# A change to a kernel

A Trainium2 kernel in raw Bass. Each change is traced through the code before it is run; then its result is given, and at the end why.

## The inputs

From the reference program:

~~~python
D_MODEL = 1024
BATCH = 1
SEQ = 512
DEPTH = 2
HEAD_DIM = 64
ROPE_THETA = 10000.0
NORM_EPS = 1e-6
BLOCK = 128
A_HEADS = 6
IDX_HEADS = 8
IDX_DIM = 64
TOPK_MAX = 256
B_GROUPS = ((128, 1), (512, 4), (2048, 16))
B_HEADS_PER_GROUP = 4
B_HEADS = B_HEADS_PER_GROUP * len(B_GROUPS)
C_HEADS = 8
C_KV_HEADS = 2
C_WINDOW = 128
N_BRANCHES = 3
D_FF = 4 * D_MODEL
IN_WIDTHS = (A_HEADS * HEAD_DIM, HEAD_DIM, HEAD_DIM,
             IDX_HEADS * IDX_DIM, IDX_DIM, IDX_HEADS,
             B_HEADS * HEAD_DIM, B_HEADS * HEAD_DIM, B_HEADS * HEAD_DIM,
             C_HEADS * HEAD_DIM, C_KV_HEADS * HEAD_DIM, C_KV_HEADS * HEAD_DIM,
             N_BRANCHES * D_MODEL)
IN_WIDTH = sum(IN_WIDTHS)
CTX_LEN = 256
GRID_W = 64
FOURIER_WIDTH = D_MODEL // 4
N_FOURIER_HEADS = 4
FOURIER_HEAD_DIM = FOURIER_WIDTH // N_FOURIER_HEADS
V_HEAD_DIM = 64
QK_NOPE_DIM = 64
QK_ROPE_DIM = 32
QK_HEAD_DIM = QK_NOPE_DIM + QK_ROPE_DIM
MLA_WIDTH = N_MLA_HEADS * V_HEAD_DIM
N_MOD = 6
def setup_inputs(seed=0):
    out = dict(first_inputs(seed))
    for name, value in second_inputs(seed + 1).items():
        if name != "x":
            out[name + "_2"] = value
    return out
def setup_inputs(seed=0):
    import zlib
    import numpy as np
    out = dict(_drawn_inputs(seed))
    spreads = {}
    factors = {'idx_k_norm': 3.43,
     'sinks': 8.0,
     'ctx_2': 3.958,
     'g_mix_2': 8.0,
     'b_fourier_2': 8.0,
     'g_q_a_2': 8.0,
     'g_kv_a_2': 8.0,
     'g_ffn_2': 6.681,
     'b_dw_2': 6.765,
     'g_final_2': 2.822}
    for name, (base, spread) in spreads.items():
        noise = np.random.default_rng([zlib.crc32(name.encode()), seed]).standard_normal(out[name].shape)
        drawn = base * np.exp(spread * noise) if base else spread * noise
        out[name] = __import__('jax').numpy.asarray(drawn.astype(out[name].dtype))
    for name, factor in factors.items():
        out[name] = (out[name] * factor).astype(out[name].dtype)
    return out
~~~

## The kernel

This version passes the check below. Parts that the changes do not touch are left out, as marked.

~~~python
from contextlib import ExitStack
import numpy as np
import concourse.bass as bass
from concourse import mybir
P = 128
F32 = mybir.dt.float32
F32R = mybir.dt.float32r
I32 = mybir.dt.int32
ACT = mybir.ActivationFunctionType
ALU = mybir.AluOpType
AX = mybir.AxisListType
D = 1024
# ... lines 13 to 15 left out
DEPTH = 2
HD = 64
# ... lines 18 to 36 left out
SL_A, SL_B, SL_BV, SL_C, SL_ADA, SL_MERGE, SL_WO, SL_MLP, SLABS1 = 0, 5, 11, 14, 18, 42, 62, 66, 98
ADA_SLABS = SL_MERGE - SL_ADA
# ... lines 39 to 48 left out
NORMS1 = 2
# ... lines 50 to 55 left out
def shape_constants():
# ... lines 57 to 66 left out
    half = HD // 2
    inv = (np.float32(10000.0) ** (-np.arange(half, dtype=np.float32) / np.float32(half))).astype(np.float32)
    inv = np.tile(inv, 4)[:, None]
    sign = np.where((np.arange(P) // half) % 2 == 0, -1.0, 1.0).astype(np.float32)[:, None]
# ... lines 71 to 84 left out
SLAB_BASE2 = DEPTH * SLABS1
SLABS_ALL = DEPTH * (SLABS1 + SLABS2)
# ... lines 87 to 99 left out
def slab2(l, c, i=0, step=0):
    return slab_of(SLAB_BASE2 + l * SLABS2 + c, 0, 0, i, step)
def pieces(l, both=None):
    lat, con = (0, T, 0), (1, TC, T)
    return (lat, con) if (l == 0 if both is None else both) else (lat,)
def win_steps(l):
# ... lines 106 to 108 left out
    for side, n, c0 in pieces(l, True):
        out.append(("norm", f"mix{l}{side}", KT, n, c0))
        if side == 0:
            out.append(("slab", 0))
        out += [("tile", c, side, n, c0) for c in order[0] if side == 0 or both(c)]
    out += [("split", 0), ("slab", 1)]
    out += [("tile", c, side, n, c0) for side, n, c0 in pieces(l, True) for c in order[1] if side == 0 or both(c)]
    out += [("split", 1)]
    for side, n, c0 in pieces(l):
        out.append(("norm", f"q{l}{side}", 3, n, c0))
        if side == 0:
            out.append(("slab", 2))
        out += [("tile", c, side, n, c0) for c in order[2]]
    out.append(("split", 2))
    for side, n, c0 in pieces(l, True):
        out.append(("norm", f"kv{l}{side}", 1, n, c0))
        if side == 0:
            out.append(("slab", 3))
        out.append(("tile", 6, side, n, c0))
    out.append(("split", 3))
    numbered = []
    for step in out:
# ... lines 131 to 137 left out
def norms2():
    k, n, out = (DEPTH * NORMS1 + 1) * KT, DEPTH * NORMS1 + 1, {}
# ... lines 140 to 196 left out
def two_stacks(nc, io, out):
    m, s = Names(), Names()
    with ExitStack() as ctx:
        at = 16512
        m.hT, at = place(nc, at, "hT", [P, KT, T])
        m.wst, at = place(nc, at, "wst", [P, 2, SLAB])
        m.whi, at = place(nc, at, "whi", [P, 2, SLAB], F32R)
        m.wlo, at = place(nc, at, "wlo", [P, 2, SLAB], F32R)
# ... lines 205 to 330 left out
        s.hi_ready, s.lo_ready = sem("hi_ready"), sem("lo_ready")
# ... lines 332 to 387 left out
        def hold(engine, sem, value):
            engine.wait_ge(sem, value)
            engine.sem_inc(s.held, 1)
        @block.sync
        def _(sp):
            sp.dma_start(m.sm1[:, :], io["small_1"]).then_inc(s.gain_in, 16)
            sp.dma_start(m.wst[:, 0, :], io["weights"][0]).then_inc(s.loaded[0], 16)
            for k in range(0, KT, 2):
                sp.dma_start(m.hT[:, k:k + 2, :], io["x_t"][:, k:k + 2, :]).then_inc(s.h_in[k // 2], 16)
            sp.dma_start(m.wst[:, 1, :], io["weights"][1]).then_inc(s.loaded[1], 16)
# ... lines 398 to 400 left out
            with sp.Fori(1, SLABS_ALL // 2) as i:
                for slot in range(2):
                    sp.wait_ge(s.hi_ready, 2 * i + slot + 1)
                    sp.wait_ge(s.lo_ready, 2 * i + slot + 1)
                    sp.dma_start(m.wst[:, slot, :],
                                 io["weights"][bass.ds(2 * i + slot, 1)].rearrange("a p n -> p (a n)")
                                 ).then_inc(s.loaded[slot], 16)
            sp.wait_ge(s.final_ready, 1)
            sp.dma_start(out, m.hT[:, :, :]).then_inc(s.out_done, 16)
            sp.wait_ge(s.out_done, 16)
        @block.gpsimd
        def _(pool):
            def stage(item, parity, g, tile_ap, row0, qb):
                if g == 0:
                    pool.wait_ge(s.s_done, item + 1)
                return nc.gpsimd.tensor_copy(
                    m.qs[row0:row0 + HD, parity, g, :],
# ... lines 418 to 427 stand in the diff
                        for par in range(2):
                            item = item0 + IT_IDX + (qb - 1) * IDX_HEADS + 2 * i + par
                            stage(item, par, 0, pick(m.IQ, i), par * HD, qb).then_inc(s.q_staged, 1)
                for qb in range(QB):
                    with pool.Fori(0, A_HEADS // 2) as i:
                        for par in range(2):
                            item = item0 + IT_A + qb * A_HEADS + 2 * i + par
                            stage(item, par, 0, pick(m.AQ, i), par * HD, qb).then_inc(s.q_staged, 1)
                for qb in range(QB):
                    with pool.Fori(0, B_HPG // 2) as i:
                        for par in range(2):
                            item = item0 + IT_B + qb * B_HPG + 2 * i + par
                            for g in range(3):
                                last = stage(item, par, g, pick(m.BQK, 2 * g + i), par * HD, qb)
                            last.then_inc(s.q_staged, 1)
                for qb in range(QB):
                    with pool.Fori(0, C_HEADS // 2) as i:
# ... lines 445 to 450 stand in the diff
                    for n, (qb, j, side) in enumerate(items2(l)):
                        item = item_base2(l) + len(items2(l)) * hg + n
                        hold(pool, s.s2_done, item + 1)
                        c = side * T + qb * P
                        nc.gpsimd.tensor_copy(m.qs2[0:QH, n % 2, :], m.Q4[0:QH, j, c:c + P]).then_inc(s.q2_staged, 1)
        @block.tensor
        def _(pe):
            def slab_split(slab):
                pe.wait_ge(s.hi_ready, slab + 3)
                pe.wait_ge(s.lo_ready, slab + 3)
            def columns_tile(bank, slot, kts, col, rh, rl, k0=0, late=()):
                for n, k in enumerate(kts):
                    for k_late, sem_, value in late:
                        if k == k_late:
                            pe.wait_ge(sem_, value)
                    w_hi = m.whi[:, slot, k * 256 + col:k * 256 + col + P]
                    w_lo = m.wlo[:, slot, k * 256 + col:k * 256 + col + P]
# ... lines 468 to 472 left out
            def tokens_tile(bank, slot, block_, col, n):
                for k in range(KT):
                    x_hi = m.xh[:, k, block_ * P:(block_ + 1) * P]
                    x_lo = m.xl[:, k, block_ * P:(block_ + 1) * P]
                    w_hi = m.whi[:, slot, k * 256 + col:k * 256 + col + n]
                    w_lo = m.wlo[:, slot, k * 256 + col:k * 256 + col + n]
# ... lines 479 to 547 left out
            pe.sem_inc(s.sq_used, 2)
            pe.sem_inc(s.s_done, 2)
            pe.sem_inc(s.t_done, 2)
            pe.sem_inc(s.pv_done, 2)
            for l in range(DEPTH):
                slab0, tile0, free0 = l * SLABS1, l * TILES1, l * FREES1
# ... lines 554 to 558 left out
                for sl in range(5):
                    slab_split(slab0 + SL_A + sl)
                    for t in range(1 if sl == 4 else 2):
                        bank_free(v)
                        late = [(k, s.x_ready, l * NORMS1 * KT + k + 1) for k in range(KT)] if v == FR_A else ()
                        done(columns_tile(v % 4, (SL_A + sl) % 2, range(KT), t * P, m.xh, m.xl, late=late))
                        if v == (3 if l == 0 else 0):
                            if l == 0:
                                pe.wait_ge(s.consts_in, 16)
                            norm_sums(l * NORMS1)
# ... lines 569 to 577 left out
                with pe.Fori(0, 3) as i:
                    for sl in range(2):
                        slab_split(slab0 + SL_B + 2 * i + sl)
                        for t in range(2):
                            bank_free(FR_B + 4 * i + 2 * sl + t)
                            done(columns_tile((FR_B + 2 * sl + t) % 4, (SL_B + sl) % 2, range(KT), t * P,
# ... lines 584 to 592 left out
                for sl in range(3):
                    slab_split(slab0 + SL_BV + sl)
                    for b in range(QB):
                        v = FR_BV + 4 * sl + b
                        bank_free(v)
                        done(tokens_tile(v % 4, (SL_BV + sl) % 2, b, 0, 256))
                for sl in range(2):
                    slab_split(slab0 + SL_C + sl)
                    for t in range(2):
                        v = FR_C + 2 * sl + t
                        bank_free(v)
                        done(columns_tile(v % 4, (SL_C + sl) % 2, range(KT), t * P, m.xh, m.xl))
                slab_split(slab0 + SL_C + 2)
                v = FR_C + 4
                bank_free(v)
                done(columns_tile(v % 4, (SL_C + 2) % 2, range(KT), 0, m.xh, m.xl))
                slab_split(slab0 + SL_C + 3)
                v = FR_C + 5
                bank_free(v)
                done(columns_tile(v % 4, (SL_C + 3) % 2, range(KT), 0, m.xh, m.xl))
# ... lines 613 to 629 left out
                def rows_of(i, slot):
                    pe.wait_ge(s.loaded[slot], 16 * ((l * SLABS1 + SL_ADA) // 2 + i + 1))
                    for k in range(KT):
                        last = pe.matmul(ps[5 + slot][0:2, 0:256], m.cs[:, k, :], m.wst[:, slot, k * 256:(k + 1) * 256],
# ... lines 634 to 655 left out
                for n, g in enumerate(groups):
                    def item(i, par, g=g, before=groups[n - 1], after=(groups + [None])[n + 1], n=n):
# ... lines 658 to 661 left out
                        elif after is not None:
# ... lines 663 to 687 left out
                with pe.Fori(0, 2) as jp:
                    for half in range(2):
                        for g in range(3):
                            c = SL_MERGE + 5 * half + g
                            slab_split(slab0 + c + 10 * jp)
                            for t in range(2):
                                u = 6 * half + 2 * g + t
                                pe.wait_ge(s.gate_free, l * 24 + 12 * jp + u + 1)
                                done(columns_tile(4 + u % 4, c % 2, range(KT), t * P, m.xh, m.xl))
                        c = SL_MERGE + 5 * half + 3
                        pe.wait_ge(s.ol_ready, (l + 1) * 9)
                        slab_split(slab0 + c + 10 * jp)
                        for b, (kts, k0) in enumerate((((0, 1, 2), 0), ((3, 4), 0), ((0, 1, 2, 3), 5))):
                            if b == 2:
                                c += 1
                                slab_split(slab0 + c + 10 * jp)
                            for t in range(2):
                                v = FR_MERGE + 6 * half + 2 * b + t
                                bank_free(v + 12 * jp)
                                done(columns_tile(v % 4, c % 2, kts, t * P, m.oh, m.ol, k0))
                hold(pe, s.m_ready, (l + 1) * KT - 2)
                with pe.Fori(0, 2) as i:
                    for sl in range(2):
                        slab_split(slab0 + SL_WO + 2 * i + sl)
                        for t in range(2):
                            v = FR_WO + 2 * sl + t
                            bank_free(v + 4 * i)
                            done(columns_tile(v % 4, (SL_WO + sl) % 2, range(KT), t * P, m.mh, m.ml,
                                              late=[(KT - 2, s.m_ready, (l + 1) * KT)] if t == 0 else ()))
                def up(q, i):
                    for sl in range(2):
                        slab_split(slab0 + SL_MLP + 8 * q + 2 * i + sl)
                        for t in range(2):
                            first = isinstance(q, int) and q == i == sl == t == 0
                            late = [(k, s.x_ready, (l * NORMS1 + 1) * KT + k + 1) for k in range(KT)] if first else ()
                            v = FR_MLP + 2 * sl + t
                            bank_free(v + 16 * q + 4 * i)
                            done(columns_tile(v % 4, (SL_MLP + sl) % 2, range(KT), t * P, m.xh, m.xl, late=late))
                            if first:
                                norm_sums(l * NORMS1 + 1)
                def down(q):
                    with pe.Fori(0, 2) as i:
                        for sl in range(2):
                            pe.wait_ge(s.acc_free, free0 + FR_MLP + 16 * q + 7 + 4)
                            late = [(KT - 1, s.acc_free, free0 + FR_MLP + 16 * q + 8 + 4)]
                            slab_split(slab0 + SL_MLP + 8 * q + 4 + 2 * i + sl)
                            for t in range(2):
                                v = FR_MLP + 8 + 2 * sl + t
                                bank_free(v + 16 * q + 4 * i)
                                done(columns_tile(v % 4, (SL_MLP + sl) % 2, range(KT), t * P, m.uh, m.ul,
# ... lines 738 to 745 left out
            norm_sums(DEPTH * NORMS1)
# ... lines 747 to 751 left out
            def columns2(bank, slot, kts, col, step, rh, rl, n, k0=0, late=()):
                for a, k in enumerate(kts):
# ... lines 754 to 756 left out
                    w_hi = m.whi[:, slot, k * step + col:k * step + col + P]
                    w_lo = m.wlo[:, slot, k * step + col:k * step + col + P]
# ... lines 759 to 777 left out
            pe.sem_inc(s.s2_done, 2)
            pe.sem_inc(s.t2_done, 2)
            pe.sem_inc(s.pv2_done, 2)
            for l in range(DEPTH):
# ... lines 782 to 787 left out
                for step in win_steps(l):
                    if step[0] == "slab":
# ... lines 790 to 801 left out
                with pe.Fori(0, 3) as hg:
# ... lines 803 to 818 left out
                    for blk in range(6):
                        b = bank2(tile, per * hg)
                        o = ps[b][:, 0:HG * VH]
                        wv = [w[:, slot, 0:512].rearrange("p (h d) -> p h d", h=HG)[:, :, VH:2 * VH]
                              for w in (m.whi, m.wlo)]
# ... lines 824 to 955 left out
        def _(act):
            def split(slab, slot, turn, tiles):
                act.wait_ge(s.loaded[slot], 16 * (turn + 1))
                if tiles is not None:
                    act.wait_ge(s.acc_ready, tiles)
                act.activation(m.whi[:, slot, :], m.wst[:, slot, :], ACT.Copy).then_inc(s.hi_ready, 1)
            def swap_halves(rope, tile_count, src, rows=P):
                if tile_count is not None:
# ... lines 964 to 1001 left out
            def mlp_slab(l, c, q, i):
                return l * SLABS1 + c + 8 * q + 2 * i, c % 2, l * (SLABS1 // 2) + c // 2 + 4 * q + i
            act.sem_inc(s.hi_ready, 2)
            act.sem_inc(s.of_ready, 2)
            act.sem_inc(s.t_copied, 2)
            act.sem_inc(s.r_ready, 2)
            act.sem_inc(s.t2_tail, 1)
            act.sem_inc(s.mh_ready, 1)
            split(0, 0, 0, None)
# ... lines 1011 to 1015 left out
            split(1, 1, 0, None)
# ... lines 1017 to 1024 left out
            for l in range(DEPTH):
                tile0, rope0, free0 = l * TILES1, l * ROPES1, l * FREES1
                def next_split(c, tiles, i=0, step=0):
                    split(*slab_of(c + 2, l, SLABS1, i, step), tile0 + tiles)
                norm(l * NORMS1)
                r = RP_A
                for sl, tiles, count in ((0, (0, 1), 2), (1, (2, 3), 4), (2, (4, 5), 6), (3, (6, 7), 8), (4, (), 9)):
# ... lines 1032 to 1034 left out
                    next_split(SL_A + sl, count)
                with act.Fori(0, 3) as i:
                    for sl in range(2):
# ... lines 1038 to 1041 left out
                        next_split(SL_B + sl, TL_B + 2 * sl + 2 + 4 * i, i, 2)
# ... lines 1043 to 1046 left out
                for sl in range(3):
                    next_split(SL_BV + sl, TL_BV + 4 * sl + 4)
                for t in range(4):
                    r = RP_C + t
                    swap_halves((rope0 + r, r % 2), tile0 + TL_C + t + 1, ps[(FR_C + t) % 4])
                    if t % 2:
                        next_split(SL_C + t // 2, TL_C + t + 1)
# ... lines 1054 to 1063 left out
                with act.Fori(0, ADA_SLABS // 2) as i:
                    for slot in range(2):
                        act.wait_ge(s.ada_used, l * ADA_SLABS + 2 * i + slot + 1)
                        act.sem_inc(s.hi_ready, 1)
                        act.sem_inc(s.lo_ready, 1)
                        act.activation(m.rows[0:2, slot, :], ps[5 + slot][0:2, 0:256], ACT.Copy
                                       ).then_inc(s.row_copied, 1)
                for sl in range(2):
                    split(*slab_of(SL_MERGE + sl, l, SLABS1), tile0 + TL_C + 9)
# ... lines 1073 to 1094 left out
                with act.Fori(0, 2) as jp:
                    for half in range(2):
                        t0 = TL_MERGE + 12 * half
                        for g in range(3):
                            for t in range(2):
                                u = 6 * half + 2 * g + t
                                act.wait_ge(s.gate_free, l * 24 + 12 * jp + u + 5)
                                act.activation(m.sg[:, 2 * g + t, :], m.sg[:, 2 * g + t, :], ACT.Sigmoid
                                               ).then_inc(s.sig_ready, 1)
                            next_split(SL_MERGE + 5 * half + g, t0 + 2 * g + 2 + 24 * jp, jp, 10)
                        next_split(SL_MERGE + 5 * half + 3, t0 + 10 + 24 * jp, jp, 10)
                        next_split(SL_MERGE + 5 * half + 4, t0 + 12 + 24 * jp, jp, 10)
                        for t in range(2):
                            act.wait_ge(s.mt_ready, l * 8 + 4 * jp + 2 * half + t + 2)
                            act.activation(m.mh[:, bass.ds(4 * jp + 2 * half + t, 1), :].rearrange("p a n -> p (a n)"),
                                           m.mt[:, t, :], ACT.Copy).then_inc(s.mh_ready, 1)
                for sl in range(4):
# ... lines 1112 to 1115 left out
                    next_split(SL_WO + sl, TL_WO + 2 * sl + 2)
                norm(l * NORMS1 + 1)
                for q in range(4):
                    with act.Fori(0, 2) as i:
                        for sl in range(2):
# ... lines 1121 to 1125 left out
                            split(*mlp_slab(l, SL_MLP + sl + 2, q, i), tile0 + TL_MLP + 2 * sl + 2 + 16 * q + 4 * i)
                    for sl in range(4):
# ... lines 1128 to 1133 left out
                        split(*slab_of(SL_MLP + 8 * q + 4 + sl + 2, l, SLABS1), tiles)
            norm(DEPTH * NORMS1)
# ... lines 1136 to 1139 left out
            def heads2(name, kt, n, dst, shift=None):
                k0 = NORMS2[name][0]
                for k in range(kt):
                    act.wait_ge(s.xn_ready, k0 + k + 1 - X_OFF)
                    src = m.xn2[:, (k0 + k) % 2, 0:n]
                    if shift is None:
# ... lines 1146 to 1151 left out
            act.wait_ge(s.sq_ready, (DEPTH * NORMS1 + 1) * KT)
# ... lines 1153 to 1156 left out
            act.sem_inc(s.exp2_ready, 2)
            act.sem_inc(s.ot2_copied, 2)
            act.sem_inc(s.ab_copied, 2)
            for l in range(DEPTH):
# ... lines 1161 to 1163 left out
                def next2(c, tiles, i=0, step=0):
                    if l == DEPTH - 1 and isinstance(i, int) and c + 2 >= SLABS2:
                        return
                    split(*slab2(l, c + 2, i, step), tiles)
                act.wait_ge(s.mod_ready, l + 1)
                t = tl["win"]
                for step in win_steps(l):
                    if step[0] == "tile":
                        t = step[1] + 1
                    elif step[0] == "split":
# ... lines 1174 to 1288 left out
        def _(dve):
            STT, TT, TS = nc.vector.scalar_tensor_tensor, nc.vector.tensor_tensor, nc.vector.tensor_scalar
            def split(slab, slot):
                dve.wait_ge(s.hi_ready, slab + 3)
                TT(m.wlo[:, slot, :], m.wst[:, slot, :], m.whi[:, slot, :].bitcast(F32), ALU.subtract
                   ).then_inc(s.lo_ready, 1)
            def rotate(rope, src, dests, cos, sin, rows=P, frees=None):
                dve.drain()
                dve.wait_ge(s.swap_ready, rope[0] + 1)
                xs = m.xs[0:rows, rope[1], :]
                ins = TT(m.xc[0:rows, :], src[0:rows, :], cos[0:rows, :], ALU.mult)
                if frees:
                    ins.then_inc(s.acc_free, frees)
                TT(xs, xs, sin[0:rows, :], ALU.mult)
                dve.drain()
                for r0, r1, dst in dests:
                    ins = TT(dst, m.xc[r0:r1, :], m.xs[r0:r1, rope[1], :], ALU.add)
                ins.then_inc(s.rope_done, 1)
            def col(buf, i):
                return buf[:, bass.ds(i, 1), :].rearrange("p a n -> p (a n)")
            def squares(h):
                dve.drain()
# ... lines 1311 to 1320 stand in the diff
                nc.vector.reciprocal(m.rstd[:, :], m.rstd[:, :])
                dve.drain()
            def tail(n, k, gain):
                dve.wait_ge(s.xh_ready, n * KT + k + 1)
                STT(m.xl[:, k, :], m.hT[:, k, :], m.sm1[:, gain + k:gain + k + 1], m.xh[:, k, :].bitcast(F32),
                    ALU.mult, ALU.subtract).then_inc(s.x_ready, 1)
            def attention(item0, soft0, pairs, segs, width, parts, normalize_before, sink=None):
                def item(i, par):
                    n = soft0 + 2 * i + par
                    dve.wait_ge(s.t_done, n + 1)
                    least = -TAKEN
                    nmax = m.nmax[:, par:par + 1]
                    hold(dve, s.s_done, item0 + 2 * i + par + 3)
                    if sink is not None:
                        least = m.S[:, par, width - 1:width]
                        nc.vector.tensor_copy(least, sink(par, i))
# ... lines 1337 to 1345 left out
                    if parts:
                        dve.sem_inc(s.max_ready, 1)
                    else:
                        ins.then_inc(s.max_ready, 1)
                        dve.drain()
                    dve.sem_inc(s.s_free, 1)
                for par in range(2):
                    item(0, par)
                normalize_before()
                with dve.Fori(1, pairs) as i:
                    for par in range(2):
                        item(i, par)
            def normalize(group, soft_end, heads, dst):
                dve.wait_ge(s.pv_done, soft_end + 2)
                nc.vector.reciprocal(m.rden[:, 0:heads], m.den[:, group % 2, 0:heads])
                dve.drain()
                TT(dst.rearrange("p (h d) -> p h d", d=HD),
# ... lines 1363 to 1369 stand in the diff
            dve.sem_inc(s.s_free, 2)
            dve.sem_inc(s.part_free, 3)
            dve.sem_inc(s.r_used, 2)
            dve.sem_inc(s.mt_ready, 1)
            dve.sem_inc(s.t2_copied, 1)
# ... lines 1375 to 1387 stand in the diff
            c2 = float(np.float32(np.round((TWO_PI - c1) * 2 ** 19) / 2 ** 19))
            c3 = float(np.float32(TWO_PI - c1 - c2))
            nc.vector.tensor_copy(m.ang[:, :], m.posi[:, :])
            dve.drain()
            TS(m.ang[:, :], m.ang[:, :], inv, None, ALU.mult)
            for which, dst in ((0, m.red), (1, m.ang)):
                dve.drain()
                TS(m.turns[:, :], m.ang[:, :], 1.0 / TWO_PI, 0.25 if which == 0 else 0.0, ALU.mult, ALU.add)
                dve.drain()
                TS(m.turns[:, :], m.turns[:, :], ROUND, -ROUND, ALU.add, ALU.add)
                dve.drain()
                STT(dst[:, :], m.turns[:, :], -c1, m.ang[:, :], ALU.mult, ALU.add)
                dve.drain()
                STT(dst[:, :], m.turns[:, :], -c2, dst[:, :], ALU.mult, ALU.add)
                dve.drain()
# ... lines 1403 to 1406 left out
                    dve.drain()
                TS(dst[:, :], dst[:, :], 3.1415925, -3.1415925, ALU.min, ALU.max).then_inc(s.angles, 1)
            TS(m.nsink[:, :], m.sm1[:, 42:58], -1.0, None, ALU.mult)
            dve.wait_ge(s.h_squared, KT)
            half = KT // 2
            while half > 1:
                TT(m.BQK[:, 0:half, :], m.BQK[:, 0:half, :], m.BQK[:, half:2 * half, :], ALU.add)
                dve.drain()
                half //= 2
            TT(m.sq[:, 1, :], m.BQK[:, 0, :], m.BQK[:, 1, :], ALU.add)
            dve.wait_ge(s.tables, 2)
            TS(m.sinT[:, :], m.sinT[:, :], sign, None, ALU.mult)
            dve.drain()
            for l in range(DEPTH):
                slab0, tile0, rope0 = l * SLABS1, l * TILES1, l * ROPES1
# ... lines 1422 to 1429 stand in the diff
                for sl in range(5):
                    if sl < 4:
                        for t in range(2):
                            tile = r
                            src = ps[(FR_A + tile) % 4]
                            if tile < 3:
                                dst = whole(m.AQ[:, tile, :])
                            elif tile == 3:
                                dst = [(0, HD, m.AK[0:HD, :]), (0, HD, m.AK[HD:P, :])]
                            else:
                                dst = whole(m.IQ[:, tile - 4, :])
                            if tile == 3:
                                dve.wait_ge(s.swap_ready, rope0 + r + 1)
                                TT(m.vT[HD:P, 0, :], src[HD:P, :], m.rstd[HD:P, :], ALU.mult)
                            rotate((rope0 + r, r % 2), src, dst, m.cosR, m.sinR, frees=1)
                            r += 1
                    if sl == 4:
                        dve.wait_ge(s.acc_ready, tile0 + 9)
                        TT(m.vT[HD:P, 1, :], ps[(FR_A + 8) % 4][HD:P, :], m.rstd[HD:P, :], ALU.mult
                           ).then_inc(s.vt_ready, 1)
                        TT(m.ikraw[0:HD, :], ps[(FR_A + 8) % 4][0:HD, :], m.rstd[0:HD, :], ALU.mult
                           ).then_inc(s.acc_free, 1)
                        dve.drain()
                        TT(m.iknorm[0:HD, :], m.ikraw[0:HD, :], m.ikraw[0:HD, :], ALU.mult).then_inc(s.ik_sq, 1)
                        dve.wait_ge(s.acc_ready, tile0 + 17)
                        turned = ps[(FR_A + 9) % 4][:, :].rearrange("p (j b d) -> p j b d", j=2, b=QB)
# ... lines 1456 to 1469 stand in the diff
                nc.vector.reciprocal(m.rik[0:HD, :], m.rik[0:HD, :])
                dve.drain()
                STT(m.iknorm[0:HD, :], m.ikraw[0:HD, :], m.sm1[0:HD, 40 + l:41 + l], m.rik[0:HD, :],
                    ALU.mult, ALU.mult).then_inc(s.ik_norm, 1)
                rotate((rope0 + RP_IK, RP_IK % 2), m.iknorm, [(0, HD, m.IK[0:HD, :]), (0, HD, m.IK[HD:P, :])],
                       m.cosT, m.sinT, HD)
                dve.wait_ge(s.rtok_done, l + 1)
                nc.vector.tensor_copy(m.rtok[:, :], ps[5][:, 0:QB])
                dve.drain()
                for sl in range(3):
                    for b in range(QB):
                        t = 4 * sl + b
# ... lines 1482 to 1493 stand in the diff
                dve.wait_ge(s.vt_ready, 2 * l + 2)
                dve.sem_inc(s.acc_free, 1)
                dve.wait_ge(s.acc_ready, tile0 + TL_C + 9)
                nc.vector.tensor_copy(m.VC[:, :, :].rearrange("p b n -> p (b n)"), ps[(FR_C + 6) % 4][:, :]
                                      ).then_inc(s.acc_free, 3)
                offs = {1: 0, 2: 256, 3: 640}
                dve.wait_ge(s.masks_in, 16)
                for qb in range(1, QB):
                    n = (qb + 1) * P
                    acc = m.MA[:, offs[qb]:offs[qb] + n]
                    nc.vector.tensor_copy(acc, m.masks[:, M_CAUSAL + 512 - n:M_CAUSAL + 512])
                    with dve.Fori(0, IDX_HEADS // 2) as i:
                        for par in range(2):
                            dve.drain()
                            dve.wait_ge(s.r_ready, l * IT_A + IT_IDX + (qb - 1) * IDX_HEADS + 2 * i + par + 3)
                            STT(acc, m.R[:, par, 0:n], m.IW[:, qb, bass.ds(2 * i + par, 1)], acc,
                                ALU.mult, ALU.add).then_inc(s.r_used, 1)
                for qb in range(1, QB):
                    n = (qb + 1) * P
                    acc = m.MA[:, offs[qb]:offs[qb] + n]
                    dve.drain()
                    with dve.Fori(0, TOPK // 8) as _i:
                        nc.vector.max(m.top8[:, :], acc)
                        dve.drain()
                        nc.vector.match_replace(acc, m.top8[:, :], acc, TAKEN)
                        dve.drain()
                    TS(acc, acc, 0.5 * TAKEN, NEG, ALU.is_gt, ALU.mult)
# ... lines 1521 to 1528 stand in the diff
                        n = (qb + 1) * P
                        near = P if qb == 0 else 2 * P
                        mk = lambda base, size, w: m.masks[:, base + size - w:base + size]
                        it0, sx0, heads, dst = ((IT_A, SX_A, A_HEADS, m.OA), (IT_B, SX_B, B_HPG, m.OB),
                                                (IT_C, SX_C, C_HEADS, m.OC))[branch]
                        sink, width = None, n
                        if branch == 0:
                            mask = mk(M_CAUSAL, 512, n) if qb == 0 else m.MA[:, offs[qb]:offs[qb] + n]
                            segs = lambda par: [(par, 0, n, mask)]
                        elif branch == 1:
                            width = near + 2 * n
                            segs = lambda par: [(0, 0, near, mk(M_B0, 256, near)), (1, near, n, mk(M_B1, 512, n)),
                                                (2, near + n, n, mk(M_B2, 512, n))]
                        else:
                            width = near + 1
                            segs = lambda par: [(par, 0, near, mk(M_C, 256, near))]
                            sink = lambda par, i: m.nsink[:, bass.ds(l * 8 + 4 * par + i, 1)]
                        before = (lambda args=last_group: normalize(*args)) if last_group else (lambda: None)
                        soft0 = l * SOFTS1 + sx0 + qb * heads
                        attention(l * ITEMS1 + it0 + qb * heads, soft0, heads // 2, segs, width, branch == 1, before,
                                  sink)
                        last_group = (branch * QB + qb, soft0 + heads, heads, dst[:, qb, :])
                normalize(*last_group)
                for j in range(9):
                    dve.wait_ge(s.oh_ready, l * 9 + j + 1)
                    TT(m.ol[:, j, :], m.of[:, j % 2, :], m.oh[:, j, :].bitcast(F32), ALU.subtract
                       ).then_inc(s.ol_ready, 1)
                with dve.Fori(0, 2) as jp:
                    for half in range(2):
                        for g in range(3):
                            for t in range(2):
                                u = 6 * half + 2 * g + t
# ... lines 1561 to 1567 stand in the diff
                                dve.drain()
                                dve.wait_ge(s.acc_ready, tile0 + TL_MERGE + 12 * half + 6 + 2 * b + t + 1 + 24 * jp)
                                if b == 0 and t == 0:
                                    dve.wait_ge(s.sig_ready, l * 24 + 12 * jp + 6 * half + 6)
                                if b == 0:
                                    dve.wait_ge(s.mh_ready, l * 8 + 4 * jp + 2 * half + 1)
                                    TT(m.mt[:, t, :], ps[v % 4][:, :], m.sg[:, t, :], ALU.mult).then_inc(s.acc_free, 1)
                                    continue
                                TT(m.mtmp[:, :], ps[v % 4][:, :], m.sg[:, 2 * b + t, :], ALU.mult
                                   ).then_inc(s.acc_free, 1)
                                dve.drain()
# ... lines 1579 to 1587 stand in the diff
                            TT(col(m.ml, k), m.mt[:, t, :], col(m.mh, k).bitcast(F32), ALU.subtract
                               ).then_inc(s.m_ready, 1)
                dve.drain()
                nc.vector.memset(m.sq[:, 1, :], 0.0)
                for sl in range(4):
                    for t in range(2):
                        j = 2 * sl + t
                        dve.wait_ge(s.acc_ready, tile0 + TL_WO + j + 1)
# ... lines 1596 to 1605 stand in the diff
                            for t in range(2):
                                n = l * 32 + 8 * q + 4 * i + 2 * sl + t
                                dve.wait_ge(s.acc_ready, tile0 + TL_MLP + 16 * q + 4 * i + 2 * sl + t + 1)
                                STT(m.ur[:, t, :], ps[(FR_MLP + 2 * sl + t) % 4][:, :], 0.0, m.rstd[:, :],
                                    ALU.max, ALU.mult).then_inc(s.relu_ready, 1)
                                dve.drain()
                                TT(m.us[:, t, :], m.ur[:, t, :], m.ur[:, t, :], ALU.mult)
                                dve.drain()
                                dve.wait_ge(s.uh_ready, n + 1)
# ... lines 1615 to 1621 stand in the diff
                    for sl in range(4):
                        for t in range(2):
                            j = 2 * sl + t
                            dve.wait_ge(s.acc_ready, tile0 + TL_MLP + 8 + 16 * q + j + 1)
                            h = m.hT[:, j, :]
                            TT(h, h, ps[(FR_MLP + j) % 4][:, :], ALU.add).then_inc(s.acc_free, 1)
                            if q == 3:
# ... lines 1629 to 1635 stand in the diff
            for k in range(KT):
                STT(m.hT[:, k, :], m.hT[:, k, :], m.sm1[:, 32 + k:33 + k], m.rstd[:, :], ALU.mult, ALU.mult)
            dve.drain()
            def norm2(name, kt, n, src, gain, shift=None, dst=None, width=D):
                k0, n0 = NORMS2[name]
                if summed(name):
                    dve.drain()
                    dve.sem_inc(s.sq_ready, kt)
                while later:
                    split(*later.pop())
                for k in range(0 if summed(name) else kt):
                    dve.wait_ge(s.sq_used, k0 + k + 1)
                    h = src(k)
                    TT(m.sq2[:, (k0 + k) % 2, 0:n], h, h, ALU.mult).then_inc(s.sq_ready, 1)
                dve.wait_ge(s.sq_used, k0 + kt + 2)
# ... lines 1651 to 1657 left out
                for k in range(kt):
                    if dst is None:
# ... lines 1660 to 1662 left out
                        normed(0)
                    if k + 1 < kt:
                        if k:
                            dve.wait_ge(s.x_ready, k0 + k - X_OFF)
                        normed(k + 1)
                    head, tail = dst
                    xn = m.xn2[:, (k0 + k) % 2, 0:n]
                    dve.wait_ge(s.xh_ready, k0 + k + 1 - X_OFF)
                    if shift is None:
                        last = TT(tail(k), xn, head(k).bitcast(F32), ALU.subtract)
                    else:
                        last = STT(tail(k), xn, shift(k), head(k).bitcast(F32), ALU.add, ALU.subtract)
                    last.then_inc(s.x_ready, 1)
                return last
            def x_pair(side):
                a, b = (m.xch, m.xcl) if side else (m.xh, m.xl)
                return (lambda k: a[:, k, :]), (lambda k: b[:, k, :])
            dve.sem_inc(s.o2_ready, 2)
            dve.wait_ge(s.sm2_in, 16)
            later = []
            for l in range(DEPTH):
                tl = tiles2(l)
                lat_con = pieces(l)
                ns = len(lat_con)
                def next2(c, i=0, step=0):
                    if l == DEPTH - 1 and isinstance(i, int) and c + 2 >= SLABS2:
                        return
                    number, slot, _ = slab2(l, c + 2, i, step)
                    if c in (S2_FOUR + 5, SLABS2 - 1):
                        later.append((number, slot))
                    else:
                        split(number, slot)
                def ready(tile):
                    dve.wait_ge(s.acc_ready, tile + 1)
                mod = m.mod[:, :, :, :].rearrange("p a k s -> p (a k s)")
                TT(mod, m.mods[:, l, :], m.sm2[:, C2["b_ada"] + 96 * l:C2["b_ada"] + 96 * (l + 1)], ALU.add)
# ... lines 1699 to 1711 left out
                for step in win_steps(l):
                    if step[0] == "split":
# ... lines 1714 to 1730 left out
                    elif step[0] == "tile":
# ... lines 1732 to 1744 left out
                        else:
                            nc.vector.tensor_copy(m.krr[64:96, 0, T:TA], bank[64:96, 0:n]).then_inc(s.acc_free, 1)
                            dve.drain()
                            dve.sem_inc(s.kr_ready, 1)
# ... lines 1749 to 1812 left out
                for j in range(6):
                    for side, w, _ in lat_con:
                        head, tail = x_pair(side)
                        dve.wait_ge(s.oth_ready, at_ + 1)
                        TT(tail(2 + j), m.ot2[:, n % 2, 0:w], head(2 + j).bitcast(F32), ALU.subtract
# ... lines 1818 to 1821 left out
                for side, w, c0 in lat_con:
                    for c in range(2):
                        dve.wait_ge(s.f2h_ready, f + 1)
                        TT(m.f2l[:, c, c0:c0 + w], m.f2[:, c, 0:w], m.f2h[:, c, c0:c0 + w].bitcast(F32), ALU.subtract
# ... lines 1826 to 1828 left out
                for c in range(2):
                    bf = m.sm2[:, C2["b_f"] + 2 * l + c:C2["b_f"] + 2 * l + c + 1]
                    for side, n, _ in lat_con:
                        head, tail = x_pair(side)
                        dve.wait_ge(s.oth_ready, at_ + 1)
                        STT(tail(c), ps[t % 4][:, 0:n], bf, head(c).bitcast(F32), ALU.add, ALU.subtract
# ... lines 1835 to 1839 left out
                dve.sem_inc(s.mixed, 2 * ns)
# ... lines 1841 to 1863 left out
                for c, (pair0, pairs, first) in enumerate(FFN_CHUNKS):
                    with dve.Fori(0, pairs // 2) as i:
                        for sl in range(2):
                            for side, n, c0 in lat_con:
# ... lines 1868 to 1885 left out
                                TT(m.gl[:, bass.ds(u, 1), c0:c0 + n].rearrange("p a n -> p (a n)"), m.gu[:, 0:n],
                                   m.gh[:, bass.ds(u, 1), c0:c0 + n].rearrange("p a n -> p (a n)").bitcast(F32),
                                   ALU.subtract).then_inc(s.gl_ready, 1)
# ... lines 1889 to 1997 left out
~~~

## The check

Each version is built for the chip and then run in the instruction-level simulator with its race detector on. The run must end, and the outputs must be finite and agree with the reference within bounds. A version can fail by a data race, a semaphore race, a deadlock, NaN or inf, wrong values, a read of memory that it has not written, or a refusal by the build. The simulator fills memory that was never written with NaN and refuses most reads of bytes that still belong to an earlier tile.

## Change 1, to the kernel above

~~~diff
--- before.py
+++ after.py
@@ -418,10 +418,18 @@
                     tile_ap[row0:row0 + HD, qb * P:(qb + 1) * P])
             def pick(buf, i):
                 return buf[:, bass.ds(i, 1), :].rearrange("p a n -> p (a n)")
+            def split(slab, slot):
+                pool.wait_ge(s.hi_ready, slab + 3)
+                nc.gpsimd.tensor_tensor(m.wlo[:, slot, :], m.wst[:, slot, :], m.whi[:, slot, :].bitcast(F32),
+                                        ALU.subtract).then_inc(s.lo_ready, 1)
+            pool.sem_inc(s.lo_ready, 2)
             nc.gpsimd.memset(m.qs[:, :, :, :], 0.0)
             pool.drain()
             for l in range(DEPTH):
                 item0 = l * ITEMS1
+                for c in range(SL_ADA):
+                    split(l * SLABS1 + c, c % 2)
+                pool.drain()
                 hold(pool, s.rope_done, l * ROPES1 + ROPES1 + 2)
                 for qb in range(1, QB):
                     with pool.Fori(0, IDX_HEADS // 2) as i:
@@ -445,6 +453,12 @@
                         for par in range(2):
                             item = item0 + IT_C + qb * C_HEADS + 2 * i + par
                             stage(item, par, 0, pick(m.CQ, i), par * HD, qb).then_inc(s.q_staged, 1)
+                pool.drain()
+                for c in range(SL_MERGE, SLABS1):
+                    split(l * SLABS1 + c, c % 2)
+            for c in range(2):
+                split(SLAB_BASE2 + c, c % 2)
+            pool.drain()
             for l in range(DEPTH):
                 with pool.Fori(0, 3) as hg:
                     hold(pool, s.acc_free, tiles2(l)["hg"] - FREE_OFF + (24 if l == 0 else 20) * (hg + 1) + 4)
@@ -1311,10 +1325,8 @@
                 TT(m.sq[:, 0, :], h, h, ALU.mult)
                 dve.drain()
                 TT(m.sq[:, 1, :], m.sq[:, 1, :], m.sq[:, 0, :], ALU.add)
-            def stats(n, split_between=None):
+            def stats(n):
                 dve.sem_inc(s.sq_ready, KT)
-                if split_between is not None:
-                    split(*split_between)
                 dve.wait_ge(s.sq_used, (n + 1) * KT + 2)
                 TS(m.rstd[:, :], ps[4][:, :], 1.0 / D, EPS, ALU.mult, ALU.add).then_inc(s.var_ready, 1)
                 dve.wait_ge(s.std_ready, n + 1)
@@ -1363,7 +1375,6 @@
                    ps[6 + group % 2][:, 0:heads * HD].rearrange("p (h d) -> p h d", d=HD),
                    m.rden[:, 0:heads].unsqueeze(2).broadcast_to([P, heads, HD]), ALU.mult).then_inc(s.o_ready, 1)
                 dve.drain()
-            dve.sem_inc(s.lo_ready, 2)
             dve.sem_inc(s.acc_free, 4)
             dve.sem_inc(s.rope_done, 2)
             dve.sem_inc(s.o_ready, 2)
@@ -1375,13 +1386,11 @@
             dve.sem_inc(s.gu_ready, 1)
             dve.sem_inc(s.gate_free, 4)
             dve.sem_inc(s.xn_ready, DEPTH * NORMS1 * KT)
-            split(0, 0)
             dve.wait_ge(s.gain_in, 16)
             for k in range(KT):
                 if k % 2 == 0:
                     dve.wait_ge(s.h_in[k // 2], 16)
                 tail(0, k, 0)
-            split(1, 1)
             dve.wait_ge(s.pos_in, 16)
             dve.wait_ge(s.consts_in, 16)
             c1 = 6.28125
@@ -1422,8 +1431,6 @@
                 stats(l * NORMS1)
                 TT(m.cosR[:, :], m.cosT[:, :], m.rstd[:, :], ALU.mult)
                 TT(m.sinR[:, :], m.sinT[:, :], m.rstd[:, :], ALU.mult).then_inc(s.rstd_ready, 1)
-                def next_split(c, i=0, step=0):
-                    split(slab0 + c + 2 + i * step, c % 2)
                 def whole(ap):
                     return [(0, P, ap)]
                 r = RP_A
@@ -1456,14 +1463,12 @@
                         nc.vector.tensor_copy(m.VA[:, :, :], turned[:, 0, :, :])
                         TS(m.IW[:, :, :], turned[:, 1, :, 0:IDX_HEADS], float(np.float32(IDX_HEADS ** -0.5)), None,
                            ALU.mult).then_inc(s.acc_free, 8)
-                    next_split(SL_A + sl)
                 with dve.Fori(0, 3) as i:
                     for sl in range(2):
                         for t in range(2):
                             j = 2 * sl + t
                             rotate((rope0 + RP_B + 4 * i + j, (RP_B + j) % 2), ps[(FR_B + j) % 4],
                                    whole(col(m.BQK, 4 * i + j)), m.cosR, m.sinR, frees=1)
-                        next_split(SL_B + sl, i, 2)
                 dve.wait_ge(s.ik_stat, l + 1)
                 TS(m.rik[0:HD, :], ps[4][0:HD, :], 1.0 / HD, EPS, ALU.mult, ALU.add).then_inc(s.ik_var, 1)
                 dve.wait_ge(s.ik_std, l + 1)
@@ -1482,12 +1487,9 @@
                         dve.wait_ge(s.acc_ready, tile0 + TL_BV + t + 1)
                         TS(m.VB[:, b, sl * 256:(sl + 1) * 256], ps[(FR_BV + t) % 4][:, 0:256], m.rtok[:, b:b + 1], None,
                            ALU.mult).then_inc(s.acc_free, 1)
-                    next_split(SL_BV + sl)
                 for t in range(4):
                     r = RP_C + t
                     rotate((rope0 + r, r % 2), ps[(FR_C + t) % 4], whole(m.CQ[:, t, :]), m.cosR, m.sinR, frees=1)
-                    if t % 2:
-                        next_split(SL_C + t // 2)
                 rotate((rope0 + RP_C + 4, (RP_C + 4) % 2), ps[(FR_C + 4) % 4], whole(m.CK[:, :]), m.cosR, m.sinR, frees=1)
                 dve.wait_ge(s.acc_ready, tile0 + TL_C + 6)
                 TT(m.vT[:, 0, :], ps[(FR_C + 5) % 4][:, :], m.rstd[:, :], ALU.mult).then_inc(s.vt_ready, 1)
@@ -1521,8 +1523,6 @@
                 hold(dve, s.ada_turned, (l + 1) * ADA_SLABS)
                 nc.vector.tensor_copy(m.mods[:, bass.ds(l, 1), :].rearrange("p a n -> p (a n)"),
                                       ps[7][:, 0:6 * KT * 2])
-                for sl in range(2):
-                    split(slab0 + SL_MERGE + sl, sl)
                 last_group = None
                 for branch in range(3):
                     for qb in range(QB):
@@ -1561,7 +1561,6 @@
                                 dve.wait_ge(s.acc_ready, tile0 + TL_MERGE + 12 * half + 2 * g + t + 1 + 24 * jp)
                                 TT(m.sg[:, 2 * g + t, :], ps[4 + u % 4][:, :], m.rstd[:, :], ALU.mult
                                    ).then_inc(s.gate_free, 1)
-                            next_split(SL_MERGE + 5 * half + g, jp, 10)
                         for b in range(3):
                             for t in range(2):
                                 v = FR_MERGE + 6 * half + 2 * b + t
@@ -1579,9 +1578,6 @@
                                 ins = TT(m.mt[:, t, :], m.mt[:, t, :], m.mtmp[:, :], ALU.add)
                                 if b == 2:
                                     ins.then_inc(s.mt_ready, 1)
-                            if b == 1:
-                                next_split(SL_MERGE + 5 * half + 3, jp, 10)
-                        next_split(SL_MERGE + 5 * half + 4, jp, 10)
                         for t in range(2):
                             k = 4 * jp + 2 * half + t
                             dve.wait_ge(s.mh_ready, l * 8 + k + 2)
@@ -1596,10 +1592,8 @@
                         TT(m.hT[:, j, :], m.hT[:, j, :], ps[(FR_WO + j) % 4][:, :], ALU.add).then_inc(s.acc_free, 1)
                         squares(m.hT[:, j, :])
                         tail(l * NORMS1 + 1, j, 16 + 8 * l)
-                    if sl < 3:
-                        next_split(SL_WO + sl)
-                dve.drain()
-                stats(l * NORMS1 + 1, (slab0 + SL_WO + 3 + 2, (SL_WO + 3) % 2))
+                dve.drain()
+                stats(l * NORMS1 + 1)
                 for q in range(4):
                     with dve.Fori(0, 2) as i:
                         for sl in range(2):
@@ -1615,7 +1609,6 @@
                                 k = 4 * i + 2 * sl + t
                                 TT(col(m.ul, k), m.us[:, t, :], col(m.uh, k).bitcast(F32), ALU.subtract
                                    ).then_inc(s.acc_free, 1)
-                            next_split(SL_MLP + sl, 8 * q + 2 * i, 1)
                     if q == 3:
                         dve.drain()
                         nc.vector.memset(m.sq[:, 1, :], 0.0)
@@ -1629,7 +1622,6 @@
                                 squares(h)
                             if q == 3 and l + 1 < DEPTH:
                                 tail((l + 1) * NORMS1, j, 8 * (l + 1))
-                        next_split(SL_MLP + 8 * q + 4 + sl)
                 dve.drain()
                 dve.sem_inc(s.acc_free, 2)
             stats(DEPTH * NORMS1)
~~~

### Trace

1. The diff, hunk by hunk.
 - Pool gains `split`: it reads `wst` and `whi`, writes `wlo`, waits `hi_ready`, increments `lo_ready`. Pool also takes over `sem_inc(s.lo_ready, 2)`.
 - Per layer, Pool splits slabs `c` 0..17 before staging.
 - After staging it splits 42..97, and after both layers `SLAB_BASE2 + 0` and `+ 1`, with drains.
 - `stats` loses `split_between`.
 - DVE loses its seed, `split(0, 0)`, `split(1, 1)`, `next_split` and every call of it in A, B, BV, C, MERGE, WO and MLP, and the pair for slabs 42 and 43.
 - DVE keeps its own `split` for the second stack (`next2`, `later`).

2. Does every slab still get one low half? SLABS1 = 98, SL_ADA = 18, SL_MERGE = 42. For l = 0 Pool does 0..17 and 42..97; for l = 1 it does 98..115 and 140..195; then 196 and 197, since SLAB_BASE2 = 196. Slabs 18..41 are the 24 for which ACT does `act.sem_inc(s.lo_ready, 1)`. The old DVE calls ended at `SL_MLP + 8*3 + 4 + 3 + 2` = 66 + 33 = 99, which is 197 for l = 1. Coverage is equal. 98, 18, 42 and 196 are all even, so `c % 2` is the slot the loads use.

3. Operands: all three are SBUF tensors, `[P, SLAB]`, subtracted with a float32 view of `whi`. Nothing is in PSUM, which the Trainium skill says GpSimd cannot reach. Each core reads only partitions it owns, and the values come from ACT and DMA behind semaphores. No legality problem appears.

4. Could `wlo` be overwritten while PE reads it? ACT's `split` waits `acc_ready, tiles`, the last tile using that slot, before it increments `hi_ready`. Pool waits `hi_ready >= slab + 3`. For slab 2 that is 5: seed 2 plus slabs 0, 1 and 2, so slab 2's high half follows PE's use of slab 0. For slab 42, ACT waits `tile0 + TL_C + 9`, after slab 16's tiles. Pool's write is ordered.
 `wst` is reloaded for slab n only at `lo_ready >= n + 1`, that is seed 2 and slabs 0..n-2. `whi` is rewritten only after PE, which itself waited `lo_ready >= slab + 3`, has finished. Within Pool's own runs these close.

5. Does Pool's program order deadlock? Slabs 0..17 feed the projections, which need no staged `qs`. Pool then holds on `rope_done`, stages index, A, B and C items, and returns to 42. ACT's high halves of 42 and 43 precede attention; the load of 44 waits `lo_ready >= 45` and simply stalls until Pool splits 42. PE asks for `slab_split(slab0 + SL_MERGE)` only after the `groups` loop, so staging needs no slab from 42 on. Layer 1's 98 and 99 follow 97 in Pool's loop, as PE needs them. No cycle in the printed lines.

6. Which DVE orderings went with the removed `hi_ready` waits? In MERGE, `sg` is read after `sig_ready, l*24 + 12*jp + 6*half + 6`, all six sigmoids of the half. `mt` is rewritten after `mh_ready, l*8 + 4*jp + 2*half + 1`, the seed plus all earlier copies. In MLP each `ur` slot is followed by `uh_ready, n + 1`. `tail` waits `xh_ready`; `rotate` waits `swap_ready`; `stats` waits `sq_used`, and the drain before its `sq_ready` increment stays. At the start, `h_squared` and `tables` are still awaited.
 The same-engine dependencies keep their drains: `rotate` opens with one, the `b` loop opens with one, and one follows `mtmp`. These close.

7. `lo_ready` now has three incrementing engines: Pool, ACT, and DVE in the second stack. Each handoff needs an order.
 Pool to ACT, 17 to 18: PE runs `slab_split(slab0 + SL_C + 3)`, waiting `lo_ready >= 20` for l = 0, before the ADA matmuls. ACT's ADA increments follow `ada_used`, so slab 17 is counted first. Closed, with `ada_used` taken as the ADA matmuls' signal, since its increment is left out.
 ACT to Pool, 41 to 42: Pool waits `hi_ready >= 45`, and ACT puts its last `sem_inc(s.lo_ready, 1)` before its split of 42. Closed.
 Pool's layer 0 to layer 1 is one queue's own order through the same instructions.

8. Pool to DVE, 197 to 198. Is Pool's increment for 197 ordered before DVE's for 198?
 Pool's last is `split(SLAB_BASE2 + 1, 1)`: it waits `hi_ready >= 200`, and its increment takes `lo_ready` to 200.
 DVE's first should be at `("split", 0)`: `next2(0)` gives slab 198, and `split` waits `hi_ready >= 201`. That step's DVE lines are left out, but `next2` and the step list show this number.
 Trace back `hi_ready` 201. ACT's split of 198 waits `loaded[0]`, whose load waits `hi_ready >= 199` and `lo_ready >= 199`; that covers Pool through 196 only. ACT also waits for the tiles of `order[0]`, which use slab 196. PE needs `lo_ready >= 199` for that.
 In `win_steps`, `out += [("split", 0), ("slab", 1)]` puts PE's demand for slab 197 after those tiles. Its wait is `lo_ready >= 200`, and nothing before DVE's split requires it.

9. Can another path carry Pool's 197 to DVE? The final `stats`, `out_done`, `sm2_in`, `mod_ready` and the first norm are PE, ACT, DVE and SP signals in the printed code. Pool's drain after 197 orders only Pool. `later` defers only `S2_FOUR + 5` and `SLABS2 - 1`, not c = 0. `q2_staged` comes after the `win_steps` phase. No printed edge connects them.

10. Consequence: with Pool still inside 197, `lo_ready` is 199. DVE's 198 can raise it to 200. PE's `slab_split(197)` and SP's wait for load 199 (`2 * 99 + 1 + 1` = 200) are then both met by the wrong increment. PE could read slot 1 of `wlo` and SP could overwrite slot 1 of `wst` while Pool uses them.
 Before the change DVE issued both 197 and 198, so its queue ordered the increments. In time, Pool's 197 starts during the end of layer 1 and has a long lead, so values would probably come out right; the fault is the missing order.

11. Weighing: coverage, slots, operand rules, deadlock and the removed DVE waits all close. The remaining fault is the count at 200 on `lo_ready`, reachable by Pool's 197 or DVE's 198. The data hazards on `wlo` and `wst` follow from that wait, so the ambiguous wait comes first. The forecast is a semaphore race at the change of stacks, with some doubt because the second-stack split lines are partly left out.

Verdict before the run: it fails with a semaphore race (chance of passing: 30 in 100).

### Result

The version failed with a semaphore race.

~~~text
SemaphoreRace: DVE (I-23420) increments semaphore 108:lo_ready from 200 to 201 and is not ordered after SP (I-25936)'s wait for it >= 200, which can be met by Pool (I-1709) (incremented it to 200) and also by this update: on hardware the wait may pass after either.
~~~

## Trying a fix

Steps 8 to 10 found it: Pool's increment to 200 is slab 197's, DVE's to 201 slab 198's, and SP's wait for 200 precedes load 199. DVE must wait for all first-stack splits, 2 + 198 = SLAB_BASE2 + 4, before its first; one wait before its layer loop suffices.

~~~diff
--- before.py
+++ after.py
@@ -1672,4 +1672,5 @@
             dve.sem_inc(s.o2_ready, 2)
             dve.wait_ge(s.sm2_in, 16)
+            dve.wait_ge(s.lo_ready, SLAB_BASE2 + 4)
             later = []
             for l in range(DEPTH):
~~~

Only Pool can bring `lo_ready` to 200 now, so every DVE increment follows the one that SP's and PE's waits for 200 count. No cycle appears: Pool's split of 197 needs ACT's high half, which ACT issues before its final `norm` and which needs nothing of DVE's second stack. The handoffs around slabs 18 to 41 are ordered as the trace found. What remains is a fault hidden by this one, perhaps in left-out lines. Chance of passing: 88 in 100.

The patched version passed the check.

The run confirms that the wait for 200 cures the fault, in the simulator and not on a chip. "all first-stack splits" miscounts: 198 is 150 splits by Pool and 48 increments by ACT, and includes slabs 196 and 197 of the second stack. Standing before the layer loop, the wait gives up any overlap of Pool's 197 with DVE's work up to its first second-stack split. Of the handoffs around slabs 18 to 41, the one from 17 to 18 rests on the left-out increment of `ada_used`; the one from 41 to 42 stands in printed lines.

## Why change 1 failed

The rule behind the message: an increment that a `>=` wait did not count, but by which it can also be met in place of one that it did, must be ordered after that wait or after the increments that it did count. DVE's first second-stack increment was ordered after neither, since `hi_ready` vouched for Pool only through slab 196. In the passing kernel DVE issued both increments, so its queue order protected the count.

A chip could be harmed if Pool is late, as step 10 describes. Not run.

The trace in hindsight. Step 8 decided it, by asking whether Pool's last increment precedes DVE's first; steps 9 and 10 hold as well. Their numbers recount: 2 + 198 = 200, 198 + 3 = 201, and 2 * 99 + 0 + 1 = 199.

Step 8 rested on left-out DVE and PE lines around `("split", 0)` and on `order[0]`; step 7 on the unprinted increment of `ada_used`. The message settles the missing order. The patched version's pass shows that Pool's program order met no deadlock in the simulator, as step 5 expected. Step 10's view that values would probably come out right is not tested by either run. The runs showed no second fault.

To carry over. When part of a counted semaphore's increments moves to another engine, check each handoff between incrementing engines: for each `>=` wait, an increment that the wait does not count, but by which it can also be met in place of one that it counts, must be ordered after that wait or after the increments that it counts; an order through a wait one count short of that is not enough by itself.
